# A change to a kernel

A Trainium2 kernel in Tile. Each change is traced through the code before it is run; then its result is given, and at the end why.

## The inputs

From the reference program:

~~~python
D_MODEL = 1024
BATCH = 1
SEQ = 512
DEPTH = 2
CHUNK = 64
Q_BLOCK = 128
N_MIXERS = 2
ATTN_HEADS = 8
ATTN_HEAD_DIM = 64
ATTN_WIDTH = ATTN_HEADS * 2 * ATTN_HEAD_DIM
ROPE_DIM = ATTN_HEAD_DIM // 4
ROPE_THETA = 500000.0
CONV_WIDTH = 3
CONV_CH = D_MODEL
D_FF = -(-8 * D_MODEL // (3 * 256)) * 256
ALPHA = (2 * DEPTH) ** 0.25
BETA = (8 * DEPTH) ** -0.25
N_ATTN_LAYERS = (DEPTH + 1) // 2
N_CONV_LAYERS = DEPTH // 2
LN_EPS = 1e-5
NEG_INF = -1e30
kernel_name = "hybrid_diffattn_shortconv_deepnorm"
_drawn_inputs = setup_inputs
def setup_inputs(seed: int = 0) -> dict:
    key = jax.random.key(seed)
    ks = jax.random.split(key, 18)
    f32 = jnp.float32
    def nrm(k, shape, scale):
        return jax.random.normal(k, shape, f32) * scale
    NA, NC, Dh = N_ATTN_LAYERS, N_CONV_LAYERS, ATTN_HEAD_DIM
    return {
        'x': nrm(ks[0], (BATCH, SEQ, D_MODEL), 1.0),
        'attn_w_qkv': nrm(ks[1], (NA, D_MODEL, 3 * ATTN_WIDTH), D_MODEL ** -0.5),
        'attn_w_o': nrm(ks[2], (NA, ATTN_WIDTH, D_MODEL), ATTN_WIDTH ** -0.5 * BETA),
        'attn_lambda_q1': nrm(ks[3], (NA, Dh), 0.1),
        'attn_lambda_k1': nrm(ks[4], (NA, Dh), 0.1),
        'attn_lambda_q2': nrm(ks[5], (NA, Dh), 0.1),
        'attn_lambda_k2': nrm(ks[6], (NA, Dh), 0.1),
        'attn_subln_g': 1.0 + nrm(ks[7], (NA, 2 * Dh), 0.02),
        'conv_w_in': nrm(ks[8], (NC, D_MODEL, 3 * CONV_CH), D_MODEL ** -0.5),
        'conv_w': nrm(ks[9], (NC, CONV_WIDTH, CONV_CH), CONV_WIDTH ** -0.5),
        'conv_w_out': nrm(ks[10], (NC, CONV_CH, D_MODEL), CONV_CH ** -0.5 * BETA),
        'ffn_w_gate': nrm(ks[11], (DEPTH, D_MODEL, D_FF), D_MODEL ** -0.5),
        'ffn_w_up': nrm(ks[12], (DEPTH, D_MODEL, D_FF), D_MODEL ** -0.5),
        'ffn_w_down': nrm(ks[13], (DEPTH, D_FF, D_MODEL), D_FF ** -0.5 * BETA),
        'ln1_g': 1.0 + nrm(ks[14], (DEPTH, D_MODEL), 0.02),
        'ln1_b': nrm(ks[15], (DEPTH, D_MODEL), 0.02),
        'ln2_g': 1.0 + nrm(ks[16], (DEPTH, D_MODEL), 0.02),
        'ln2_b': nrm(ks[17], (DEPTH, D_MODEL), 0.02),
    }
def setup_inputs(seed=0):
    import zlib
    import numpy as np
    out = dict(_drawn_inputs(seed))
    spreads = {}
    factors = {'attn_lambda_q1': 6.489,
     'attn_lambda_k1': 4.713,
     'attn_lambda_q2': 8.0,
     'attn_subln_g': 8.0}
    for name, (base, spread) in spreads.items():
        noise = np.random.default_rng([zlib.crc32(name.encode()), seed]).standard_normal(out[name].shape)
        drawn = base * np.exp(spread * noise) if base else spread * noise
        out[name] = __import__('jax').numpy.asarray(drawn.astype(out[name].dtype))
    for name, factor in factors.items():
        out[name] = (out[name] * factor).astype(out[name].dtype)
    return out
~~~

## The kernel

This version passes the check below.

~~~python
import math
from contextlib import ExitStack
import numpy as np
import concourse.bass as bass
import concourse.tile as tile
from concourse import mybir
from concourse._compat import with_exitstack
from concourse.masks import make_identity
F32 = mybir.dt.float32
F32R = mybir.dt.float32r
AF = mybir.ActivationFunctionType
ALU = mybir.AluOpType
AX = mybir.AxisListType
P = 128
S = 512
D = 1024
H = 8
DH = 64
DFF = 2816
NT = S // P
KD = D // P
KF = DFF // P
ALPHA = 4.0 ** 0.25
EPS = 1e-5
LAM0 = 0.8 - 0.6 * math.exp(-0.3 * 0)
NEG = -1e30
DOWN_GROUPS = (2, 4, 4, 4, 4, 4)
PROJ_GROUPS = (4, 4)
@with_exitstack
def trunk(ctx: ExitStack, tc: tile.TileContext, t: dict):
    nc = tc.nc
    const = ctx.enter_context(tc.tile_pool(name="const", bufs=1))
    act = ctx.enter_context(tc.tile_pool(name="act", bufs=1))
    wpool = ctx.enter_context(tc.tile_pool(name="wpool", bufs=2))
    work = ctx.enter_context(tc.tile_pool(name="work", bufs=2))
    small = ctx.enter_context(tc.tile_pool(name="small", bufs=6))
    psum = ctx.enter_context(tc.tile_pool(name="psum", bufs=8, space=bass.MemoryType.PSUM))
    def bank(name):
        return psum.tile([P, 512], F32, tag="ps", name=name)
    def split(hi, lo, src, scale=None):
        if scale is None:
            nc.scalar.copy(hi, src)
            nc.vector.tensor_tensor(lo, src, hi.bitcast(F32), op=ALU.subtract)
        else:
            nc.scalar.activation(hi, src, AF.Copy, scale=scale)
            nc.vector.scalar_tensor_tensor(
                lo, src, scale, hi.bitcast(F32), op0=ALU.mult, op1=ALU.subtract
            )
    def weights(src, k, n, name):
        raw = wpool.tile([P, k, n], F32, tag="raw", name=f"raw_{name}")
        nc.sync.dma_start(raw, src)
        hi = wpool.tile([P, k, n], F32R, tag="whi", name=f"whi_{name}")
        lo = wpool.tile([P, k, n], F32R, tag="wlo", name=f"wlo_{name}")
        split(hi, lo, raw)
        return hi, lo
    def mm3(out, lhs, rhs, first, last):
        (lh, ll), (rh, rl) = lhs, rhs
        nc.tensor.matmul(out, lh, rh, start=first, stop=False)
        nc.tensor.matmul(out, lh, rl, start=False, stop=False)
        nc.tensor.matmul(out, ll, rh, start=False, stop=last)
    ident = const.tile([P, P], F32, name="ident")
    make_identity(nc, ident)
    mhalf = const.tile([P, 4], F32, name="mhalf")
    nc.gpsimd.memset(mhalf, -0.5)
    def rsqrt(out, in_):
        nc.gpsimd.tensor_tensor(out, in_, mhalf[:, : out.shape[-1]], op=ALU.pow)
    res = act.tile([P, NT, D], F32, name="res")
    def new_xT(name):
        hi = act.tile([P, KD, S], F32R, tag="xT_hi", name=f"{name}_hi")
        lo = act.tile([P, KD, S], F32R, tag="xT_lo", name=f"{name}_lo")
        return hi, lo
    def load_norm(g, b, name):
        gt = work.tile([P, D], F32, tag="ln_g", name=f"g_{name}", bufs=1)
        bt = work.tile([P, D], F32, tag="ln_b", name=f"b_{name}", bufs=1)
        nc.sync.dma_start(gt, g.partition_broadcast(P))
        nc.sync.dma_start(bt, b.partition_broadcast(P))
        return gt, bt
    def norm_tile(tt, stats, gb, xT, out, name):
        g, b = gb
        r = res[:, tt, :]
        mv = small.tile([P, 2], F32, tag="mv", name=f"mv_{name}_{tt}")
        nc.vector.bn_aggr(mv, stats)
        ve = small.tile([P, 1], F32, tag="ve", name=f"ve_{name}_{tt}")
        nc.vector.tensor_scalar_add(ve, mv[:, 1:2], EPS)
        rstd = small.tile([P, 1], F32, tag="rstd", name=f"rstd_{name}_{tt}")
        rsqrt(rstd, ve)
        nc.vector.scalar_tensor_tensor(r, r, mv[:, 0:1], g, op0=ALU.subtract, op1=ALU.mult)
        for hf in range(2):
            sl = slice(hf * 512, (hf + 1) * 512)
            nc.vector.scalar_tensor_tensor(
                r[:, sl], r[:, sl], rstd, b[:, sl], op0=ALU.mult, op1=ALU.add
            )
            if out is not None:
                nc.sync.dma_start(out[tt * P : (tt + 1) * P, sl], r[:, sl])
                continue
            tp = bank(f"tp_{name}_{tt}_{hf}")
            for j in range(4):
                nc.tensor.transpose(
                    tp[:, j * P : (j + 1) * P], r[:, hf * 512 + j * P : hf * 512 + (j + 1) * P], ident
                )
            ks = slice(hf * 4, hf * 4 + 4)
            ts = slice(tt * P, (tt + 1) * P)
            split(xT[0][:, ks, ts], xT[1][:, ks, ts], tp.rearrange("p (k q) -> p k q", k=4))
    def project_norm(lhs, w, groups, gb, xT, out, name):
        offs = [sum(groups[:i]) for i in range(len(groups))]
        kt_all = sum(groups)
        tail = len(groups) - 2
        stats = [
            small.tile([P, 2, 6], F32, tag="stats", name=f"st_{name}_{tt}") for tt in range(NT)
        ]
        def lhs_of(k, tt):
            ts = slice(tt * P, (tt + 1) * P)
            return lhs[0][:, k, ts], lhs[1][:, k, ts]
        for hf in range(2):
            sl = slice(hf * 512, (hf + 1) * 512)
            ps = [bank(f"o_{name}_{hf}_{tt}") for tt in range(NT)]
            wt = []
            for gi, n in enumerate(groups):
                wg = weights(w[:, hf, offs[gi] : offs[gi] + n, :], n, 512, f"{name}_{hf}_{gi}")
                wt.append(wg)
                if hf == 1 and gi >= tail:
                    continue
                for j in range(n):
                    k = offs[gi] + j
                    for tt in range(NT):
                        mm3(ps[tt], lhs_of(k, tt), (wg[0][:, j, :], wg[1][:, j, :]),
                            k == 0, k == kt_all - 1)
            for tt in range(NT):
                if hf == 1:
                    for gi in range(tail, len(groups)):
                        for j in range(groups[gi]):
                            k = offs[gi] + j
                            mm3(ps[tt], lhs_of(k, tt), (wt[gi][0][:, j, :], wt[gi][1][:, j, :]),
                                k == 0, k == kt_all - 1)
                r = res[:, tt, sl]
                nc.vector.scalar_tensor_tensor(r, r, ALPHA, ps[tt], op0=ALU.mult, op1=ALU.add)
                nc.vector.bn_stats(stats[tt][:, hf, :], r)
                if hf == 1:
                    norm_tile(tt, stats[tt], gb, xT, out, name)
    xT = new_xT("x0")
    with ExitStack() as actx:
        attn = actx.enter_context(tc.tile_pool(name="attn", bufs=1))
        ahead = actx.enter_context(tc.tile_pool(name="ahead", bufs=2))
        v_sb = attn.tile([P, NT, D], F32, name="v_sb")
        oT = (
            attn.tile([P, H, S], F32R, name="oT_hi"),
            attn.tile([P, H, S], F32R, name="oT_lo"),
        )
        tabs = attn.tile([P, 4, S], F32, name="tabs")
        lam4 = attn.tile([P, 4, DH], F32, name="lam4")
        gsub = attn.tile([P, 1], F32, name="gsub")
        for k in range(KD):
            raw = ahead.tile([P, S], F32, tag="sw", name=f"xraw_{k}")
            nc.sync.dma_start(raw, t["xT"][:, k, :])
            split(xT[0][:, k, :], xT[1][:, k, :], raw)
        for ch in range(2):
            ps = [bank(f"v_{ch}_{tt}") for tt in range(NT)]
            for kg in range(4):
                wg = weights(t["wv"][:, ch, 2 * kg : 2 * kg + 2, :], 2, 512, f"v{ch}_{kg}")
                for j in range(2):
                    k = 2 * kg + j
                    for tt in range(NT):
                        ts = slice(tt * P, (tt + 1) * P)
                        mm3(ps[tt], (xT[0][:, k, ts], xT[1][:, k, ts]),
                            (wg[0][:, j, :], wg[1][:, j, :]), k == 0, k == KD - 1)
            for tt in range(NT):
                nc.scalar.copy(v_sb[:, tt, ch * 512 : (ch + 1) * 512], ps[tt])
        nc.sync.dma_start(tabs, t["rope"])
        nc.sync.dma_start(lam4, t["lam"].partition_broadcast(P))
        nc.sync.dma_start(gsub, t["subg"])
        nc.sync.dma_start(res, t["x"].rearrange("(t p) d -> p t d", p=P))
        nc.vector.tensor_scalar_mul(gsub, gsub, 1.0 - LAM0)
        ldot = attn.tile([P, 2], F32, name="ldot")
        lprod = attn.tile([P, 2, DH], F32, name="lprod")
        nc.vector.tensor_tensor(lprod, lam4[:, 0::2, :], lam4[:, 1::2, :], op=ALU.mult)
        nc.vector.reduce_sum(ldot, lprod, axis=AX.X)
        nc.scalar.activation(ldot, ldot, AF.Exp)
        nlam = attn.tile([P, 1], F32, name="nlam")
        nc.vector.tensor_tensor(nlam, ldot[:, 1:2], ldot[:, 0:1], op=ALU.subtract)
        nc.vector.tensor_scalar_add(nlam, nlam, -LAM0)
        swap = [i + 8 if i < 8 else i - 8 if i < 16 else i for i in range(32)]
        def project_qk(h):
            wg = weights(t["wqk"][h], KD, 256, f"qk{h}")
            out = []
            for i, nm in enumerate("qk"):
                ps = bank(f"{nm}_{h}")
                for k in range(KD):
                    cs = slice(i * P, (i + 1) * P)
                    mm3(ps, (wg[0][:, k, cs], wg[1][:, k, cs]),
                        (xT[0][:, k, :], xT[1][:, k, :]), k == 0, k == KD - 1)
                sw = ahead.tile([P, S], F32, tag="sw", name=f"sw_{nm}{h}")
                nc.vector.stream_shuffle(sw, ps, swap)
                rot = ahead.tile([P, S], F32, tag=f"rot{nm}", name=f"rot_{nm}{h}")
                nc.vector.tensor_tensor(rot, ps, tabs[:, 2 * i, :], op=ALU.mult)
                nc.gpsimd.tensor_tensor(sw, sw, tabs[:, 2 * i + 1, :], op=ALU.mult)
                nc.vector.tensor_tensor(rot, rot, sw, op=ALU.add)
                hi = ahead.tile([P, S], F32R, tag=f"hi{nm}", name=f"hi_{nm}{h}")
                lo = ahead.tile([P, S], F32R, tag=f"lo{nm}", name=f"lo_{nm}{h}")
                split(hi, lo, rot)
                out.append((rot, hi, lo))
            return out
        def scores(h, qk):
            (q, q_hi, q_lo), (k, k_hi, k_lo) = qk
            maps = []
            for qt in range(NT):
                n = (qt + 1) * P
                qs = slice(qt * P, (qt + 1) * P)
                ps = [bank(f"s_{h}_{qt}_{c}") for c in range(2)]
                rows = [slice(c * DH, (c + 1) * DH) for c in range(2)]
                if qt == 0:
                    for c in range(2):
                        nc.tensor.matmul(ps[c][:, :n], q[rows[c], qs], k[rows[c], :n], start=True, stop=True)
                else:
                    for step, (a, b) in enumerate(((q_hi, k_hi), (q_hi, k_lo), (q_lo, k_hi))):
                        for c in range(2):
                            nc.tensor.matmul(ps[c][:, :n], a[rows[c], qs], b[rows[c], :n],
                                             start=step == 0, stop=step == 2)
                pr = []
                for c in range(2):
                    nc.vector.memset(ps[c][:DH, n - DH : n], NEG)
                    nm = small.tile([P, 1], F32, tag="nm", name=f"nm_{h}_{qt}_{c}")
                    nc.vector.tensor_reduce(nm, ps[c][:, :n], axis=AX.X, op=ALU.max, negate=True)
                    pc = ahead.tile([P, S], F32, tag=f"p{c}", name=f"p_{h}_{qt}_{c}")
                    sm = small.tile([P, 1], F32, tag="sm", name=f"sm_{h}_{qt}_{c}")
                    nc.scalar.activation(pc[:, :n], ps[c][:, :n], AF.Exp, bias=nm, accum_out=sm)
                    rs = small.tile([P, 1], F32, tag=f"rs{c}", name=f"rs_{h}_{qt}_{c}")
                    nc.vector.reciprocal(rs, sm)
                    pr.append((pc, rs))
                (p0, r0), (p1, r1) = pr
                nc.vector.tensor_scalar(p1[:, :n], p1[:, :n], r1, nlam, op0=ALU.mult, op1=ALU.mult)
                am = ahead.tile([P, S], F32, tag="am", name=f"am_{h}_{qt}", bufs=4)
                nc.vector.scalar_tensor_tensor(am[:, :n], p0[:, :n], r0, p1[:, :n], op0=ALU.mult, op1=ALU.add)
                maps.append(am)
            return maps
        def values(h, maps):
            hs = slice(h * P, (h + 1) * P)
            ops = bank(f"o_{h}")
            for qt in range(NT):
                n = (qt + 1) * P
                tp = bank(f"aT_{h}_{qt}")
                for kb in range(qt + 1):
                    nc.tensor.transpose(tp[:, kb * P : (kb + 1) * P], maps[qt][:, kb * P : (kb + 1) * P], ident)
                aT = ahead.tile([P, S], F32, tag="aT", name=f"aTs_{h}_{qt}")
                if qt % 2:
                    nc.vector.tensor_copy(aT[:, :n], tp[:, :n])
                else:
                    nc.scalar.copy(aT[:, :n], tp[:, :n])
                for kb in range(qt + 1):
                    nc.tensor.matmul(ops[:, qt * P : (qt + 1) * P], aT[:, kb * P : (kb + 1) * P],
                                     v_sb[:, kb, hs], start=kb == 0, stop=kb == qt)
            sq = ahead.tile([P, S], F32, tag="sq", name=f"sq_{h}", bufs=1)
            nc.scalar.activation(sq, ops, AF.Square)
            ms = small.tile([P, NT], F32, tag="ms", name=f"ms_{h}")
            nc.vector.reduce_sum(ms, sq.rearrange("p (t e) -> p t e", t=NT), axis=AX.X)
            nc.vector.tensor_scalar(ms, ms, 1.0 / P, EPS, op0=ALU.mult, op1=ALU.add)
            rr = small.tile([P, NT], F32, tag="rr", name=f"rr_{h}")
            rsqrt(rr, ms)
            on = ahead.tile([P, NT, P], F32, tag="on", name=f"on_{h}", bufs=1)
            nc.vector.tensor_tensor(on, ops.rearrange("p (t e) -> p t e", t=NT),
                                    rr.unsqueeze(2).broadcast_to([P, NT, P]), op=ALU.mult)
            tp = bank(f"oT_{h}")
            for qt in range(NT):
                nc.tensor.transpose(tp[:, qt * P : (qt + 1) * P], on[:, qt, :], ident)
            split(oT[0][:, h, :], oT[1][:, h, :], tp, scale=gsub)
        qk = {}
        maps = {}
        for h in range(H + 2):
            if h < H:
                qk[h] = project_qk(h)
            if 0 <= h - 1 < H:
                maps[h - 1] = scores(h - 1, qk.pop(h - 1))
            if 0 <= h - 2 < H:
                values(h - 2, maps.pop(h - 2))
        gb = load_norm(t["ln1_g"][0:1, :], t["ln1_b"][0:1, :], "a0")
        xT1 = new_xT("x1")
        project_norm(oT, t["wo"], PROJ_GROUPS, gb, xT1, None, "wo")
    def swiglu(i, xT, xT_next, out):
        with ExitStack() as fctx:
            ffn = fctx.enter_context(tc.tile_pool(name=f"ffn{i}", bufs=1))
            fwork = fctx.enter_context(tc.tile_pool(name=f"fwork{i}", bufs=2))
            hT = (
                ffn.tile([P, KF, S], F32R, name=f"hT_hi{i}"),
                ffn.tile([P, KF, S], F32R, name=f"hT_lo{i}"),
            )
            def part(ps, wg, ts):
                for j in range(2):
                    cs = slice(j * P, (j + 1) * P)
                    for k in range(KD):
                        mm3(ps[j][:, ts], (wg[0][:, k, cs], wg[1][:, k, cs]),
                            (xT[0][:, k, ts], xT[1][:, k, ts]), k == 0, k == KD - 1)
            def finish(ft, ps):
                sg = fwork.tile([P, S], F32, tag="sg", name=f"sg{i}_{ft}")
                nc.scalar.activation(sg, ps[0], AF.Silu)
                nc.vector.tensor_tensor(sg, sg, ps[1], op=ALU.mult)
                split(hT[0][:, ft, :], hT[1][:, ft, :], sg)
            lead = 2
            wgs, pss = [], []
            for ft in range(lead):
                wgs.append(weights(t["wgu"][i, ft], KD, 256, f"gu{i}_{ft}"))
                pss.append([bank(f"gu{i}_{ft}_{j}") for j in range(2)])
                part(pss[ft], wgs[ft], slice(0, 256))
            for ft in range(lead):
                part(pss[ft], wgs[ft], slice(256, 512))
                finish(ft, pss[ft])
            for ft in range(lead, KF):
                wg = weights(t["wgu"][i, ft], KD, 256, f"gu{i}_{ft}")
                ps = [bank(f"gu{i}_{ft}_{j}") for j in range(2)]
                part(ps, wg, slice(0, S))
                finish(ft, ps)
            gb = load_norm(t["ln2_g"][i : i + 1, :], t["ln2_b"][i : i + 1, :], f"f{i}")
            project_norm(hT, t["wdn"][i], DOWN_GROUPS, gb, xT_next, out, f"dn{i}")
    xT2 = new_xT("x2")
    swiglu(0, xT1, xT2, None)
    with ExitStack() as cctx:
        cv = cctx.enter_context(tc.tile_pool(name="cv", bufs=1))
        cwork = cctx.enter_context(tc.tile_pool(name="cwork", bufs=2))
        zT = (
            cv.tile([P, KD, S], F32R, name="zT_hi"),
            cv.tile([P, KD, S], F32R, name="zT_lo"),
        )
        wc = cv.tile([P, KD, 3], F32, name="wc")
        nc.sync.dma_start(wc, t["wconv"])
        def cweights(ct):
            return [weights(t["win"][ct][:, 4 * g : 4 * g + 4, :], 4, 384, f"in{ct}_{g}") for g in range(2)]
        def cpart(ps, wgs, ts):
            for k in range(KD):
                wg, j = wgs[k // 4], k % 4
                for i in range(3):
                    cs = slice(i * P, (i + 1) * P)
                    mm3(ps[i][:, ts], (wg[0][:, j, cs], wg[1][:, j, cs]),
                        (xT2[0][:, k, ts], xT2[1][:, k, ts]), k == 0, k == KD - 1)
        def cfinish(ct, ps):
            cg = cwork.tile([P, S], F32, tag="cg", name=f"cg_{ct}")
            nc.scalar.copy(cg, ps[1])
            u = cwork.tile([P, S + 2], F32, tag="u", name=f"u_{ct}")
            nc.gpsimd.memset(u[:, 0:2], 0.0)
            nc.vector.tensor_tensor(u[:, 2:], cg, ps[2], op=ALU.mult)
            y = cwork.tile([P, S], F32, tag="y", name=f"y_{ct}")
            nc.scalar.activation(y, u[:, 0:S], AF.Copy, scale=wc[:, ct, 0:1])
            for j in (1, 2):
                nc.vector.scalar_tensor_tensor(y, u[:, j : j + S], wc[:, ct, j : j + 1], y,
                                               op0=ALU.mult, op1=ALU.add)
            nc.vector.tensor_tensor(y, y, ps[0], op=ALU.mult)
            split(zT[0][:, ct, :], zT[1][:, ct, :], y)
        w0 = cweights(0)
        ps0 = [bank(f"in0_{i}") for i in range(3)]
        cpart(ps0, w0, slice(0, 256))
        cpart(ps0, w0, slice(256, 512))
        cfinish(0, ps0)
        for ct in range(1, KD):
            w = cweights(ct)
            ps = [bank(f"in{ct}_{i}") for i in range(3)]
            cpart(ps, w, slice(0, S))
            cfinish(ct, ps)
        gb = load_norm(t["ln1_g"][1:2, :], t["ln1_b"][1:2, :], "c1")
        xT3 = new_xT("x3")
        project_norm(zT, t["wco"], PROJ_GROUPS, gb, xT3, None, "wco")
    swiglu(1, xT3, None, t["out"])
def _rope():
    pos = np.arange(S, dtype=np.float32)
    inv = np.float32(500000.0) ** (-np.arange(0, 16, 2, dtype=np.float32) / np.float32(16))
    ang = (pos[:, None] * inv[None, :].astype(np.float32)).astype(np.float32)
    cos, sin = np.cos(ang).T, np.sin(ang).T
    c = np.ones((64, S), np.float32)
    s = np.zeros((64, S), np.float32)
    c[:8], c[8:16] = cos, cos
    s[:8], s[8:16] = -sin, sin
    c, s = np.concatenate([c, c]), np.concatenate([s, s])
    k = np.float32(DH ** -0.5)
    return np.ascontiguousarray(np.stack([c * k, s * k, c, s], axis=1).astype(np.float32))
def kernel(**inputs):
    import concourse.bacc as bacc
    from concourse.bass_utils import run_bass_kernel_spmd
    a = {k: np.asarray(v) for k, v in inputs.items()}
    def rows(w):
        return w.reshape(-1, P, w.shape[-1]).transpose(1, 0, 2)
    def halves(w):
        return w.reshape(-1, P, 2, 512).transpose(1, 2, 0, 3)
    qkv = a["attn_w_qkv"][0]
    qk = np.stack([qkv[:, :D].reshape(D, H, P), qkv[:, D : 2 * D].reshape(D, H, P)], axis=2)
    win = a["conv_w_in"][0].reshape(KD, P, 3, KD, P).transpose(3, 1, 0, 2, 4)
    gu = np.stack([a["ffn_w_gate"].reshape(2, KD, P, KF, P), a["ffn_w_up"].reshape(2, KD, P, KF, P)], axis=4)
    arrays = {
        "x": a["x"][0],
        "xT": rows(a["x"][0].T),
        "wv": halves(qkv[:, 2 * D :]),
        "wqk": qk.reshape(KD, P, H, 2 * P).transpose(2, 1, 0, 3),
        "wo": halves(a["attn_w_o"][0]),
        "lam": np.stack([a["attn_lambda_q1"], a["attn_lambda_k1"], a["attn_lambda_q2"], a["attn_lambda_k2"]], axis=1),
        "subg": a["attn_subln_g"][0][:, None],
        "rope": _rope(),
        "win": win.reshape(KD, P, KD, 3 * P),
        "wconv": a["conv_w"][0].reshape(3, KD, P).transpose(2, 1, 0),
        "wco": halves(a["conv_w_out"][0]),
        "wgu": gu.transpose(0, 3, 2, 1, 4, 5).reshape(2, KF, P, KD, 2 * P),
        "wdn": np.stack([halves(a["ffn_w_down"][i]) for i in range(2)]),
        "ln1_g": a["ln1_g"], "ln1_b": a["ln1_b"], "ln2_g": a["ln2_g"], "ln2_b": a["ln2_b"],
    }
    arrays = {f"in_{k}": np.ascontiguousarray(v) for k, v in arrays.items()}
    nc = bacc.Bacc("TRN2", target_bir_lowering=False, num_devices=1, dynamic_dma_scratch_size=1024)
    t = {
        k[3:]: nc.dram_tensor(k, v.shape, mybir.dt.from_np(v.dtype), kind="ExternalInput").ap()
        for k, v in arrays.items()
    }
    t["out"] = nc.dram_tensor("out_y", (S, D), F32, kind="ExternalOutput").ap()
    with tile.TileContext(nc) as tc:
        trunk(tc, t)
    r = run_bass_kernel_spmd(nc, [arrays], core_ids=[0])
    return r.results[0]["out_y"].reshape(1, S, D)
~~~

## The check

Each version is built for the chip and then run in the instruction-level simulator with its race detector on. The run must end, and the outputs must be finite and agree with the reference within bounds. A version can fail by a data race, a semaphore race, a deadlock, NaN or inf, wrong values, a read of memory that it has not written, or a refusal by the build. The simulator fills memory that was never written with NaN and refuses most reads of bytes that still belong to an earlier tile. Tile gives a tile its slot at its first write; tiles of one tag take their slots in the order in which the code first writes them, while other ready work may be reordered; a deadlock over slots is found when the kernel is built. The race detector takes semaphore waits and drains, with what follows from them, as order. Queue order serves between TensorE's matmuls and transposes, except in the row-tile case below; on another engine it does not order a compute instruction's write after an earlier compute instruction's read, whatever the distance. It also counts as data races, when nothing orders them, two engines on one PSUM bank and 32-partition quadrant, reads included; two matmuls from different row tiles of one tiling mode into one bank and quadrant; and two Pool instructions in which different Q7 cores both read or both write the same 16 partitions, the cores being counted from each operand's start partition. A wait on an engine's compute instruction covers its earlier compute instructions. Most reads of SBUF or PSUM bytes last written under another tensor's name are refused, padding included.

## Change 1, to the kernel above

~~~diff
--- before.py
+++ after.py
@@ -84,59 +84,75 @@
         nc.vector.tensor_scalar_add(ve, mv[:, 1:2], EPS)
         rstd = small.tile([P, 1], F32, tag="rstd", name=f"rstd_{name}_{tt}")
         rsqrt(rstd, ve)
-        nc.vector.scalar_tensor_tensor(r, r, mv[:, 0:1], g, op0=ALU.subtract, op1=ALU.mult)
         for hf in range(2):
             sl = slice(hf * 512, (hf + 1) * 512)
+            nc.vector.scalar_tensor_tensor(
+                r[:, sl], r[:, sl], mv[:, 0:1], g[:, sl], op0=ALU.subtract, op1=ALU.mult
+            )
             nc.vector.scalar_tensor_tensor(
                 r[:, sl], r[:, sl], rstd, b[:, sl], op0=ALU.mult, op1=ALU.add
             )
             if out is not None:
                 nc.sync.dma_start(out[tt * P : (tt + 1) * P, sl], r[:, sl])
-                continue
-            tp = bank(f"tp_{name}_{tt}_{hf}")
-            for j in range(4):
-                nc.tensor.transpose(
-                    tp[:, j * P : (j + 1) * P], r[:, hf * 512 + j * P : hf * 512 + (j + 1) * P], ident
-                )
-            ks = slice(hf * 4, hf * 4 + 4)
-            ts = slice(tt * P, (tt + 1) * P)
-            split(xT[0][:, ks, ts], xT[1][:, ks, ts], tp.rearrange("p (k q) -> p k q", k=4))
-    def project_norm(lhs, w, groups, gb, xT, out, name):
+        def turn():
+            for hf in range(2):
+                tp = bank(f"tp_{name}_{tt}_{hf}")
+                for j in range(4):
+                    c = hf * 512 + j * P
+                    nc.tensor.transpose(tp[:, j * P : (j + 1) * P], r[:, c : c + P], ident)
+                ks = slice(hf * 4, hf * 4 + 4)
+                ts = slice(tt * P, (tt + 1) * P)
+                split(xT[0][:, ks, ts], xT[1][:, ks, ts], tp.rearrange("p (k q) -> p k q", k=4))
+        return turn if out is None else (lambda: None)
+    def project_norm(lhs, w, groups, gb, xT, out, name, early=None):
         offs = [sum(groups[:i]) for i in range(len(groups))]
-        kt_all = sum(groups)
+        last = sum(groups) - 1
         tail = len(groups) - 2
         stats = [
             small.tile([P, 2, 6], F32, tag="stats", name=f"st_{name}_{tt}") for tt in range(NT)
         ]
-        def lhs_of(k, tt):
+        turns = []
+        def group(hf, gi):
+            return weights(
+                w[:, hf, offs[gi] : offs[gi] + groups[gi], :], groups[gi], 512, f"{name}_{hf}_{gi}"
+            )
+        def step(ps, wg, gi, j, tt):
+            k = offs[gi] + j
             ts = slice(tt * P, (tt + 1) * P)
-            return lhs[0][:, k, ts], lhs[1][:, k, ts]
-        for hf in range(2):
-            sl = slice(hf * 512, (hf + 1) * 512)
-            ps = [bank(f"o_{name}_{hf}_{tt}") for tt in range(NT)]
-            wt = []
+            mm3(ps[tt], (lhs[0][:, k, ts], lhs[1][:, k, ts]), (wg[0][:, j, :], wg[1][:, j, :]),
+                k == 0, k == last)
+        def residual(ps, hf, tt):
+            r = res[:, tt, hf * 512 : (hf + 1) * 512]
+            nc.vector.scalar_tensor_tensor(r, r, ALPHA, ps[tt], op0=ALU.mult, op1=ALU.add)
+            nc.vector.bn_stats(stats[tt][:, hf, :], r)
+        ps = [bank(f"o_{name}_0_{tt}") for tt in range(NT)]
+        if early is not None:
+            early(ps, group, step)
+        else:
             for gi, n in enumerate(groups):
-                wg = weights(w[:, hf, offs[gi] : offs[gi] + n, :], n, 512, f"{name}_{hf}_{gi}")
-                wt.append(wg)
-                if hf == 1 and gi >= tail:
-                    continue
+                wg = group(0, gi)
                 for j in range(n):
-                    k = offs[gi] + j
                     for tt in range(NT):
-                        mm3(ps[tt], lhs_of(k, tt), (wg[0][:, j, :], wg[1][:, j, :]),
-                            k == 0, k == kt_all - 1)
-            for tt in range(NT):
-                if hf == 1:
-                    for gi in range(tail, len(groups)):
-                        for j in range(groups[gi]):
-                            k = offs[gi] + j
-                            mm3(ps[tt], lhs_of(k, tt), (wt[gi][0][:, j, :], wt[gi][1][:, j, :]),
-                                k == 0, k == kt_all - 1)
-                r = res[:, tt, sl]
-                nc.vector.scalar_tensor_tensor(r, r, ALPHA, ps[tt], op0=ALU.mult, op1=ALU.add)
-                nc.vector.bn_stats(stats[tt][:, hf, :], r)
-                if hf == 1:
-                    norm_tile(tt, stats[tt], gb, xT, out, name)
+                        step(ps, wg, gi, j, tt)
+        for tt in range(NT):
+            residual(ps, 0, tt)
+        ps = [bank(f"o_{name}_1_{tt}") for tt in range(NT)]
+        wt = []
+        for gi, n in enumerate(groups):
+            wt.append(group(1, gi))
+            if gi < tail:
+                for j in range(n):
+                    for tt in range(NT):
+                        step(ps, wt[gi], gi, j, tt)
+        for tt in range(NT):
+            for gi in range(tail, len(groups)):
+                for j in range(groups[gi]):
+                    step(ps, wt[gi], gi, j, tt)
+            if turns:
+                turns[-1]()
+            residual(ps, 1, tt)
+            turns.append(norm_tile(tt, stats[tt], gb, xT, out, name))
+        return turns[-1]
     xT = new_xT("x0")
     with ExitStack() as actx:
         attn = actx.enter_context(tc.tile_pool(name="attn", bufs=1))
@@ -149,105 +165,128 @@
         tabs = attn.tile([P, 4, S], F32, name="tabs")
         lam4 = attn.tile([P, 4, DH], F32, name="lam4")
         gsub = attn.tile([P, 1], F32, name="gsub")
+        ldot = attn.tile([P, 2], F32, name="ldot")
+        lprod = attn.tile([P, 2, DH], F32, name="lprod")
+        nlam = attn.tile([P, 1], F32, name="nlam")
         for k in range(KD):
             raw = ahead.tile([P, S], F32, tag="sw", name=f"xraw_{k}")
             nc.sync.dma_start(raw, t["xT"][:, k, :])
             split(xT[0][:, k, :], xT[1][:, k, :], raw)
-        for ch in range(2):
-            ps = [bank(f"v_{ch}_{tt}") for tt in range(NT)]
-            for kg in range(4):
-                wg = weights(t["wv"][:, ch, 2 * kg : 2 * kg + 2, :], 2, 512, f"v{ch}_{kg}")
-                for j in range(2):
-                    k = 2 * kg + j
-                    for tt in range(NT):
-                        ts = slice(tt * P, (tt + 1) * P)
-                        mm3(ps[tt], (xT[0][:, k, ts], xT[1][:, k, ts]),
-                            (wg[0][:, j, :], wg[1][:, j, :]), k == 0, k == KD - 1)
-            for tt in range(NT):
-                nc.scalar.copy(v_sb[:, tt, ch * 512 : (ch + 1) * 512], ps[tt])
-        nc.sync.dma_start(tabs, t["rope"])
-        nc.sync.dma_start(lam4, t["lam"].partition_broadcast(P))
-        nc.sync.dma_start(gsub, t["subg"])
-        nc.sync.dma_start(res, t["x"].rearrange("(t p) d -> p t d", p=P))
-        nc.vector.tensor_scalar_mul(gsub, gsub, 1.0 - LAM0)
-        ldot = attn.tile([P, 2], F32, name="ldot")
-        lprod = attn.tile([P, 2, DH], F32, name="lprod")
-        nc.vector.tensor_tensor(lprod, lam4[:, 0::2, :], lam4[:, 1::2, :], op=ALU.mult)
-        nc.vector.reduce_sum(ldot, lprod, axis=AX.X)
-        nc.scalar.activation(ldot, ldot, AF.Exp)
-        nlam = attn.tile([P, 1], F32, name="nlam")
-        nc.vector.tensor_tensor(nlam, ldot[:, 1:2], ldot[:, 0:1], op=ALU.subtract)
-        nc.vector.tensor_scalar_add(nlam, nlam, -LAM0)
+            if k == 0:
+                first = [weights(t["wqk"][0][:, 0:2, :], 2, 256, "qk0_0")]
+            elif k % 2 == 0:
+                first.append(weights(t["wqk"][0][:, k : k + 2, :], 2, 256, f"qk0_{k // 2}"))
+        def consts():
+            nc.sync.dma_start(tabs, t["rope"])
+            nc.sync.dma_start(lam4, t["lam"].partition_broadcast(P))
+            nc.sync.dma_start(gsub, t["subg"])
+            nc.sync.dma_start(res, t["x"].rearrange("(t p) d -> p t d", p=P))
+            nc.vector.tensor_scalar_mul(gsub, gsub, 1.0 - LAM0)
+            nc.vector.tensor_tensor(lprod, lam4[:, 0::2, :], lam4[:, 1::2, :], op=ALU.mult)
+            nc.vector.reduce_sum(ldot, lprod, axis=AX.X)
+            nc.scalar.activation(ldot, ldot, AF.Exp)
+            nc.vector.tensor_tensor(nlam, ldot[:, 1:2], ldot[:, 0:1], op=ALU.subtract)
+            nc.vector.tensor_scalar_add(nlam, nlam, -LAM0)
         swap = [i + 8 if i < 8 else i - 8 if i < 16 else i for i in range(32)]
+        qk = {h: {} for h in range(H)}
+        maps = {h: [None] * NT for h in range(H)}
+        heads = {}
+        def rotate(h, i, ps):
+            nm = "qk"[i]
+            sw = ahead.tile([P, S], F32, tag="sw", name=f"sw_{nm}{h}")
+            nc.vector.stream_shuffle(sw, ps, swap)
+            rot = ahead.tile([P, S], F32, tag=f"rot{nm}", name=f"rot_{nm}{h}")
+            nc.vector.tensor_tensor(rot, ps, tabs[:, 2 * i, :], op=ALU.mult)
+            nc.gpsimd.tensor_tensor(sw, sw, tabs[:, 2 * i + 1, :], op=ALU.mult)
+            nc.vector.tensor_tensor(rot, rot, sw, op=ALU.add)
+            hi = ahead.tile([P, S], F32R, tag=f"hi{nm}", name=f"hi_{nm}{h}")
+            lo = ahead.tile([P, S], F32R, tag=f"lo{nm}", name=f"lo_{nm}{h}")
+            split(hi, lo, rot)
+            qk[h][nm] = (rot, hi, lo)
         def project_qk(h):
-            wg = weights(t["wqk"][h], KD, 256, f"qk{h}")
-            out = []
-            for i, nm in enumerate("qk"):
-                ps = bank(f"{nm}_{h}")
-                for k in range(KD):
-                    cs = slice(i * P, (i + 1) * P)
-                    mm3(ps, (wg[0][:, k, cs], wg[1][:, k, cs]),
+            state = {}
+            def part(i, kp):
+                if h == 0:
+                    state["w"] = first[kp]
+                elif (i, kp) == (1, 0):
+                    state["w"] = weights(t["wqk"][h], KD, 256, f"qk{h}")
+                if kp == 0:
+                    state["ps", i] = bank(f"{'qk'[i]}_{h}")
+                ps, wg = state["ps", i], state["w"]
+                cs = slice(i * P, (i + 1) * P)
+                for k in (2 * kp, 2 * kp + 1):
+                    j = k % 2 if h == 0 else k
+                    mm3(ps, (wg[0][:, j, cs], wg[1][:, j, cs]),
                         (xT[0][:, k, :], xT[1][:, k, :]), k == 0, k == KD - 1)
-                sw = ahead.tile([P, S], F32, tag="sw", name=f"sw_{nm}{h}")
-                nc.vector.stream_shuffle(sw, ps, swap)
-                rot = ahead.tile([P, S], F32, tag=f"rot{nm}", name=f"rot_{nm}{h}")
-                nc.vector.tensor_tensor(rot, ps, tabs[:, 2 * i, :], op=ALU.mult)
-                nc.gpsimd.tensor_tensor(sw, sw, tabs[:, 2 * i + 1, :], op=ALU.mult)
-                nc.vector.tensor_tensor(rot, rot, sw, op=ALU.add)
-                hi = ahead.tile([P, S], F32R, tag=f"hi{nm}", name=f"hi_{nm}{h}")
-                lo = ahead.tile([P, S], F32R, tag=f"lo{nm}", name=f"lo_{nm}{h}")
-                split(hi, lo, rot)
-                out.append((rot, hi, lo))
-            return out
-        def scores(h, qk):
-            (q, q_hi, q_lo), (k, k_hi, k_lo) = qk
-            maps = []
-            for qt in range(NT):
-                n = (qt + 1) * P
-                qs = slice(qt * P, (qt + 1) * P)
-                ps = [bank(f"s_{h}_{qt}_{c}") for c in range(2)]
-                rows = [slice(c * DH, (c + 1) * DH) for c in range(2)]
-                if qt == 0:
+                if kp == 3:
+                    rotate(h, i, ps)
+            order = [(i, kp) for kp in range(4) for i in (1, 0)] if h == 0 else [
+                (i, kp) for i in (1, 0) for kp in range(4)]
+            return [lambda i=i, kp=kp: part(i, kp) for i, kp in order]
+        def project_v(pair, th):
+            state = {}
+            def part(u, half):
+                tt = 2 * th + u
+                if (u, half) == (0, 0):
+                    state["ps"] = bank(f"v_{pair}_{th}")
+                    if th == 0:
+                        heads[pair] = weights(t["wv"][pair], KD, 256, f"v{pair}")
+                ps, wg = state["ps"], heads[pair]
+                ts = slice(tt * P, (tt + 1) * P)
+                for k in range(4 * half, 4 * half + 4):
+                    mm3(ps[:, u * 256 : (u + 1) * 256], (xT[0][:, k, ts], xT[1][:, k, ts]),
+                        (wg[0][:, k, :], wg[1][:, k, :]), k == 0, k == KD - 1)
+                if (u, half) == (1, 1):
+                    nc.scalar.copy(v_sb[:, 2 * th : 2 * th + 2, pair * 256 : (pair + 1) * 256],
+                                   ps.rearrange("p (t e) -> p t e", t=2))
+            return [lambda u=u, half=half: part(u, half) for u in range(2) for half in range(2)]
+        def scores(h, qt):
+            (q, q_hi, q_lo), (k, k_hi, k_lo) = qk[h]["q"], qk[h]["k"]
+            n = (qt + 1) * P
+            qs = slice(qt * P, (qt + 1) * P)
+            ps = [bank(f"s_{h}_{qt}_{c}") for c in range(2)]
+            rows = [slice(c * DH, (c + 1) * DH) for c in range(2)]
+            if qt == 0:
+                for c in range(2):
+                    nc.tensor.matmul(ps[c][:, :n], q[rows[c], qs], k[rows[c], :n], start=True, stop=True)
+            else:
+                for step, (a, b) in enumerate(((q_hi, k_hi), (q_hi, k_lo), (q_lo, k_hi))):
                     for c in range(2):
-                        nc.tensor.matmul(ps[c][:, :n], q[rows[c], qs], k[rows[c], :n], start=True, stop=True)
-                else:
-                    for step, (a, b) in enumerate(((q_hi, k_hi), (q_hi, k_lo), (q_lo, k_hi))):
-                        for c in range(2):
-                            nc.tensor.matmul(ps[c][:, :n], a[rows[c], qs], b[rows[c], :n],
-                                             start=step == 0, stop=step == 2)
-                pr = []
-                for c in range(2):
-                    nc.vector.memset(ps[c][:DH, n - DH : n], NEG)
-                    nm = small.tile([P, 1], F32, tag="nm", name=f"nm_{h}_{qt}_{c}")
-                    nc.vector.tensor_reduce(nm, ps[c][:, :n], axis=AX.X, op=ALU.max, negate=True)
-                    pc = ahead.tile([P, S], F32, tag=f"p{c}", name=f"p_{h}_{qt}_{c}")
-                    sm = small.tile([P, 1], F32, tag="sm", name=f"sm_{h}_{qt}_{c}")
-                    nc.scalar.activation(pc[:, :n], ps[c][:, :n], AF.Exp, bias=nm, accum_out=sm)
-                    rs = small.tile([P, 1], F32, tag=f"rs{c}", name=f"rs_{h}_{qt}_{c}")
-                    nc.vector.reciprocal(rs, sm)
-                    pr.append((pc, rs))
-                (p0, r0), (p1, r1) = pr
-                nc.vector.tensor_scalar(p1[:, :n], p1[:, :n], r1, nlam, op0=ALU.mult, op1=ALU.mult)
-                am = ahead.tile([P, S], F32, tag="am", name=f"am_{h}_{qt}", bufs=4)
-                nc.vector.scalar_tensor_tensor(am[:, :n], p0[:, :n], r0, p1[:, :n], op0=ALU.mult, op1=ALU.add)
-                maps.append(am)
-            return maps
-        def values(h, maps):
-            hs = slice(h * P, (h + 1) * P)
-            ops = bank(f"o_{h}")
-            for qt in range(NT):
-                n = (qt + 1) * P
-                tp = bank(f"aT_{h}_{qt}")
-                for kb in range(qt + 1):
-                    nc.tensor.transpose(tp[:, kb * P : (kb + 1) * P], maps[qt][:, kb * P : (kb + 1) * P], ident)
-                aT = ahead.tile([P, S], F32, tag="aT", name=f"aTs_{h}_{qt}")
-                if qt % 2:
-                    nc.vector.tensor_copy(aT[:, :n], tp[:, :n])
-                else:
-                    nc.scalar.copy(aT[:, :n], tp[:, :n])
-                for kb in range(qt + 1):
-                    nc.tensor.matmul(ops[:, qt * P : (qt + 1) * P], aT[:, kb * P : (kb + 1) * P],
-                                     v_sb[:, kb, hs], start=kb == 0, stop=kb == qt)
+                        nc.tensor.matmul(ps[c][:, :n], a[rows[c], qs], b[rows[c], :n],
+                                         start=step == 0, stop=step == 2)
+            pr = []
+            for c in range(2):
+                nc.vector.memset(ps[c][:DH, n - DH : n], NEG)
+                nm = small.tile([P, 1], F32, tag="nm", name=f"nm_{h}_{qt}_{c}")
+                nc.vector.tensor_reduce(nm, ps[c][:, :n], axis=AX.X, op=ALU.max, negate=True)
+                pc = ahead.tile([P, S], F32, tag=f"p{c}", name=f"p_{h}_{qt}_{c}")
+                sm = small.tile([P, 1], F32, tag="sm", name=f"sm_{h}_{qt}_{c}")
+                nc.scalar.activation(pc[:, :n], ps[c][:, :n], AF.Exp, bias=nm, accum_out=sm)
+                rs = small.tile([P, 1], F32, tag=f"rs{c}", name=f"rs_{h}_{qt}_{c}")
+                nc.vector.reciprocal(rs, sm)
+                pr.append((pc, rs))
+            (p0, r0), (p1, r1) = pr
+            nc.vector.tensor_scalar(p1[:, :n], p1[:, :n], r1, nlam, op0=ALU.mult, op1=ALU.mult)
+            am = ahead.tile([P, S], F32, tag="am", name=f"am_{h}_{qt}", bufs=3)
+            nc.vector.scalar_tensor_tensor(am[:, :n], p0[:, :n], r0, p1[:, :n], op0=ALU.mult, op1=ALU.add)
+            maps[h][qt] = am
+        def turn_map(h, qt):
+            n = (qt + 1) * P
+            tp = bank(f"aT_{h}_{qt}")
+            for kb in range(qt + 1):
+                nc.tensor.transpose(tp[:, kb * P : (kb + 1) * P], maps[h][qt][:, kb * P : (kb + 1) * P], ident)
+            aT = ahead.tile([P, S], F32, tag="aT", name=f"aTs_{h}_{qt}")
+            nc.scalar.copy(aT[:, :n], tp[:, :n])
+            maps[h][qt] = aT
+        def values(h, qt):
+            if qt == 0:
+                heads["o", h] = bank(f"o_{h}")
+            ops = heads["o", h]
+            for kb in range(qt + 1):
+                nc.tensor.matmul(ops[:, qt * P : (qt + 1) * P], maps[h][qt][:, kb * P : (kb + 1) * P],
+                                 v_sb[:, kb, h * P : (h + 1) * P], start=kb == 0, stop=kb == qt)
+            if qt < NT - 1:
+                return
             sq = ahead.tile([P, S], F32, tag="sq", name=f"sq_{h}", bufs=1)
             nc.scalar.activation(sq, ops, AF.Square)
             ms = small.tile([P, NT], F32, tag="ms", name=f"ms_{h}")
@@ -258,23 +297,54 @@
             on = ahead.tile([P, NT, P], F32, tag="on", name=f"on_{h}", bufs=1)
             nc.vector.tensor_tensor(on, ops.rearrange("p (t e) -> p t e", t=NT),
                                     rr.unsqueeze(2).broadcast_to([P, NT, P]), op=ALU.mult)
+            heads["n", h] = on
+        def turn_head(h):
             tp = bank(f"oT_{h}")
             for qt in range(NT):
-                nc.tensor.transpose(tp[:, qt * P : (qt + 1) * P], on[:, qt, :], ident)
+                nc.tensor.transpose(tp[:, qt * P : (qt + 1) * P], heads["n", h][:, qt, :], ident)
             split(oT[0][:, h, :], oT[1][:, h, :], tp, scale=gsub)
-        qk = {}
-        maps = {}
-        for h in range(H + 2):
-            if h < H:
-                qk[h] = project_qk(h)
-            if 0 <= h - 1 < H:
-                maps[h - 1] = scores(h - 1, qk.pop(h - 1))
-            if 0 <= h - 2 < H:
-                values(h - 2, maps.pop(h - 2))
+        def attend(h):
+            steps = {i: [] for i in range(14)}
+            for qt, i in zip(range(NT), (0, 1, 2, 3)):
+                steps[i].append(lambda qt=qt: scores(h, qt))
+            for qt, i in zip(range(NT), (4, 5, 7, 9)):
+                steps[i].append(lambda qt=qt: turn_map(h, qt))
+            for qt, i in zip(range(NT), (6, 7, 9, 11)):
+                steps[i].append(lambda qt=qt: values(h, qt))
+            return steps
+        v_of = [[(0, 0), (0, 1)], [(1, 0)], [(1, 1)], [(2, 0)], [(2, 1)], [(3, 0)], [(3, 1)], []]
+        for h in range(H):
+            parts = project_qk(h)
+            for pair, th in v_of[h]:
+                parts += project_v(pair, th)
+            steps = attend(h - 1) if h else {}
+            for i, part in enumerate(parts):
+                part()
+                if h == 0 and i == 3:
+                    consts()
+                for j in range(14):
+                    if min(j * len(parts) // 12, len(parts) - 1) == i:
+                        for f in steps.get(j, ()):
+                            f()
+                if i == 2 and h >= 2:
+                    turn_head(h - 2)
+        def early(ps, group, step):
+            steps = attend(H - 1)
+            wgs = [group(0, 0), group(0, 1)]
+            parts = [(h, th) for h in range(H) for th in range(2)]
+            for i, (h, th) in enumerate(parts):
+                if i == 14:
+                    turn_head(H - 1)
+                for tt in (2 * th, 2 * th + 1):
+                    step(ps, wgs[h // 4], h // 4, h % 4, tt)
+                for f in steps.get(i, ()):
+                    f()
+                if i == 2:
+                    turn_head(H - 2)
         gb = load_norm(t["ln1_g"][0:1, :], t["ln1_b"][0:1, :], "a0")
         xT1 = new_xT("x1")
-        project_norm(oT, t["wo"], PROJ_GROUPS, gb, xT1, None, "wo")
-    def swiglu(i, xT, xT_next, out):
+        turn = project_norm(oT, t["wo"], PROJ_GROUPS, gb, xT1, None, "wo", early)
+    def swiglu(i, xT, turn, xT_next, out):
         with ExitStack() as fctx:
             ffn = fctx.enter_context(tc.tile_pool(name=f"ffn{i}", bufs=1))
             fwork = fctx.enter_context(tc.tile_pool(name=f"fwork{i}", bufs=2))
@@ -299,6 +369,8 @@
                 wgs.append(weights(t["wgu"][i, ft], KD, 256, f"gu{i}_{ft}"))
                 pss.append([bank(f"gu{i}_{ft}_{j}") for j in range(2)])
                 part(pss[ft], wgs[ft], slice(0, 256))
+                if ft == 0:
+                    turn()
             for ft in range(lead):
                 part(pss[ft], wgs[ft], slice(256, 512))
                 finish(ft, pss[ft])
@@ -308,9 +380,9 @@
                 part(ps, wg, slice(0, S))
                 finish(ft, ps)
             gb = load_norm(t["ln2_g"][i : i + 1, :], t["ln2_b"][i : i + 1, :], f"f{i}")
-            project_norm(hT, t["wdn"][i], DOWN_GROUPS, gb, xT_next, out, f"dn{i}")
+            return project_norm(hT, t["wdn"][i], DOWN_GROUPS, gb, xT_next, out, f"dn{i}")
     xT2 = new_xT("x2")
-    swiglu(0, xT1, xT2, None)
+    turn = swiglu(0, xT1, turn, xT2, None)
     with ExitStack() as cctx:
         cv = cctx.enter_context(tc.tile_pool(name="cv", bufs=1))
         cwork = cctx.enter_context(tc.tile_pool(name="cwork", bufs=2))
@@ -345,6 +417,7 @@
         w0 = cweights(0)
         ps0 = [bank(f"in0_{i}") for i in range(3)]
         cpart(ps0, w0, slice(0, 256))
+        turn()
         cpart(ps0, w0, slice(256, 512))
         cfinish(0, ps0)
         for ct in range(1, KD):
@@ -354,8 +427,8 @@
             cfinish(ct, ps)
         gb = load_norm(t["ln1_g"][1:2, :], t["ln1_b"][1:2, :], "c1")
         xT3 = new_xT("x3")
-        project_norm(zT, t["wco"], PROJ_GROUPS, gb, xT3, None, "wco")
-    swiglu(1, xT3, None, t["out"])
+        turn = project_norm(zT, t["wco"], PROJ_GROUPS, gb, xT3, None, "wco")
+    swiglu(1, xT3, turn, None, t["out"])
 def _rope():
     pos = np.arange(S, dtype=np.float32)
     inv = np.float32(500000.0) ** (-np.arange(0, 16, 2, dtype=np.float32) / np.float32(16))
@@ -383,7 +456,7 @@
     arrays = {
         "x": a["x"][0],
         "xT": rows(a["x"][0].T),
-        "wv": halves(qkv[:, 2 * D :]),
+        "wv": qkv[:, 2 * D :].reshape(KD, P, 4, 2 * P).transpose(2, 1, 0, 3),
         "wqk": qk.reshape(KD, P, H, 2 * P).transpose(2, 1, 0, 3),
         "wo": halves(a["attn_w_o"][0]),
         "lam": np.stack([a["attn_lambda_q1"], a["attn_lambda_k1"], a["attn_lambda_q2"], a["attn_lambda_k2"]], axis=1),
~~~

### Trace

1. The diff, in order.
   - `norm_tile`: the subtract/multiply is split per 512-column half. The transposes move into a returned closure `turn`, using "ps" banks `tp_*` and `xT`.
   - `project_norm`: helpers `group`, `step` and `residual`, an optional `early`, and turns run one tile late.
   - Attention: `ldot`, `lprod` and `nlam` are allocated earlier. `first` holds four small qk weight tiles (tags raw/whi/wlo, bufs=2). `consts` becomes a function.
   - `project_qk` runs in parts. `project_v` works per head pair, two row tiles in one bank. `scores`, `turn_map` and `values` work per qt. Tag "am" goes from 4 to 3 bufs, and `aT` is always copied on ScalarE. `turn_head` is separate.
   - A new schedule loop and `early` for head 7.
   - `swiglu` and conv call the pending `turn`; `wv` is relaid on the host.

2. `norm_tile` halves. For hf=0, `r[:, 0:512]` gets (r-mean)*g, then *rstd+b; hf=1 does columns 512-1023. The operations are elementwise, and `mv` and `rstd` come from full-row stats finished beforehand. `g[:, sl]` and `b[:, sl]` match the same columns. The values are unchanged.

3. Does a deferred turn run before its xT columns are read? In `project_norm`, tt=1 calls the turn of tile 0, tt=2 that of tile 1 and tt=3 that of tile 2; tile 3's is returned. In `swiglu`, `part(pss[0], wgs[0], slice(0, 256))` reads tiles 0 and 1 only, then `turn()` writes columns 384-511, and `slice(256, 512)` is read later. Conv does the same between its two `cpart` calls. For `out` not None the closure is a no-op. The closure binds `r`, `tt`, `name` and `xT` of its own call; `res`, `ident` and `xT` live in `const`/`act`, which outlive `actx` and `fctx`. Every column has a writer before its reader.

4. PSUM at those points: `gu0` 2 banks, turn 2, `gu1` 2, six of eight. Conv: 3+2. In hf=1 of `project_norm`: 4 accumulators plus 2 for a turn, and hf=0 banks are freed by `residual`. All fit.

5. `first`: four tiles with two slots. Does qk0_2's first write deadlock? It needs qk0_0 released. That tile's readers are parts (1,0) and (0,0), which need only xT k=0,1 and banks k_0, q_0, the first two of tag "ps". None waits for qk0_2. xraw tiles (tag "sw", 2 slots) free on their own splits. So TensorE runs the kp=0 parts, the slot frees, and qk0_2 follows; qk0_3 likewise after kp=1. The order `(i, kp) for kp in range(4) for i in (1, 0)` releases tile by tile, so no cycle forms. Operand index `j = k % 2` suits a 2-deep tile.

6. Later weights, two slots:
   - v0 follows qk0_3, with both halves used in h=0.
   - h=1: qk1, then v1 (th=0).
   - h=2: qk2 takes qk1's slot while v1 waits for th=1 at the end of h=2.
   - h=3: qk3 in qk2's slot, then v2 in v1's. h=4: qk4 in qk3's.
   - h=5, 6: v3 beside qk6. h=7: qk7.
   - `early` then takes two wo groups as qk6/v3 and qk7 end.
   
   There are never three live tiles. Each is at most 8 KiB per partition (8*256*4 or 4*512*4), as before, and "am" shrinks, so space does not grow.

7. v values. `wv` reshaped (KD,P,4,256) and transposed to (4,P,KD,256) gives pair columns 256*pair. The bank holds u=0 in columns 0-255 and u=1 in 256-511. The u=0 group ends (k=7) before u=1's start. A `first_mm` matmul clears bits, not data, over the whole bank on the quadrants it writes, as the Trainium skill's PSUM page says, so u=0's finished sums survive. The copy writes `v_sb[:, 2*th:2*th+2, ...]` in matching shape. Readers: head 0 in h=1 and head 1 in h=2 need pair 0 (h=0); head 2 in h=3 needs pair 1 (h=1, 2); head 4 in h=5 needs pair 2 (h=3, 4); head 6 in h=7 needs pair 3 (h=5, 6). All are written earlier.

8. "am" with 3 slots: scores write am_0..am_3 at steps 0..3, and `turn_map` 0 comes at step 4. Does am_3 block its own releaser? am_3 needs am_0 freed by the aT_0 transposes, which need a bank after s_3's pair (and q_h at part 4). The s_3 banks free on the Exp reads, whose `p` slots (2) come from am_1's read; q_h frees on rotation. None needs am_3. aT_0's own SBUF slot comes from the preceding head's `values`. The cycle does not close.

9. "aT", 2 slots: aT_0 at step 4, aT_1 at 5; values 0 at 6; step 7 is turn_map 2 then values 1; step 9 is turn_map 3 then values 2; values 3 at 11. aT_2 takes aT_0's slot, aT_3 takes aT_1's. With h=7 (8 parts), `j * 8 // 12` sends steps 0,1 to part 0, 3,4 to part 2 and 11 to part 7, so order holds. With 12 parts it is one step each.

10. Bank o_h: four column groups in sequence, each finished before the next start, read after qt=3. During h it coexists with q, a v bank and aT: under eight.

11. `on`, bufs=1: on_{h-1} is written at step 11 of loop h; `turn_head(h-2)` at i=2 frees on_{h-2} before. Heads 0-5 turn in h=2..7, head 6 at i=2 of `early`, head 7 at i=14 before its steps. `early` reads oT head 6 at i=12 and head 7 at i=14, 15. Each is written in time.

12. `early` banks: four accumulators live throughout, plus an s pair, then o_7 plus aT or oT. Seven at most need be held together, and the s pairs drain on their own. Each accumulator has its own bank, with start at k=0 and stop at k=7.

13. `consts` runs at i=3 of h=0; `rotate` first reads `tabs` at i=6. `nlam`, `gsub` and `res` are read later. rot/hi/lo tags have 2 slots: head h's are written in loop h, and head h-2's last reader was in loop h-1.

14. New engine uses: ScalarE copies PSUM to SBUF for `aT`, legal. The row-tiled score matmuls (c=0,1) keep separate banks, and bank reuse passes through reader waits that Tile makes.

15. Forecast: no fault was found. The riskiest access is the third `first` weight tile (with am_3 next); the kp-major order `for kp in range(4) for i in (1, 0)` frees its slot without needing it. The change is expected to pass.

Verdict before the run: it passes the check (chance of passing: 87 in 100).

### Result

The version passed the check.

## Why change 1 passed

A near version read memory that it had not written, or went out of bounds:

~~~text
RuntimeError: Attempt to read data for sbuf tensor tabs_92 (id: 14) accessed memory that's uninitialized
~~~

From that version to this one:

~~~diff
--- before.py
+++ after.py
@@ -313,13 +313,18 @@
                 steps[i].append(lambda qt=qt: values(h, qt))
             return steps
+        v_of = [[(0, 0), (0, 1)], [(1, 0)], [(1, 1)], [(2, 0)], [(2, 1)], [(3, 0)], [(3, 1)], []]
         for h in range(H):
-            parts = project_qk(h) + project_v(h // 2, h % 2)
+            parts = project_qk(h)
+            for pair, th in v_of[h]:
+                parts += project_v(pair, th)
             steps = attend(h - 1) if h else {}
             for i, part in enumerate(parts):
                 part()
-                if h == 0 and i == 7:
+                if h == 0 and i == 3:
                     consts()
-                for f in steps.get(i, ()):
-                    f()
+                for j in range(14):
+                    if min(j * len(parts) // 12, len(parts) - 1) == i:
+                        for f in steps.get(j, ()):
+                            f()
                 if i == 2 and h >= 2:
                     turn_head(h - 2)
~~~

The place most easily broken is a read traced before its writer. In loop h=0 the parts run k, q for each `kp`. Part 6 is `(1, 3)` and part 7 is `(0, 3)`. `rotate` at part 6 is therefore the first reader of `tabs`. The line `if h == 0 and i == 3:` runs `consts()`, with its `nc.sync.dma_start(tabs, t["rope"])`, before that.

The near version had `i == 7`, so `rotate` of k read `tabs` while its load still stood later in the code. The message names `tabs_92` as uninitialized. It does not name the reader, which is likely a multiply by `tabs[:, 2 * i, :]` or `tabs[:, 2 * i + 1, :]` for k of head 0. The rule comes from the stated check: a version can fail by a read of memory that it has not written. Tile orders conflicting accesses as the code traces them, so a later write cannot serve an earlier read.

The other changed lines close a second ordering fault. With `project_v(h // 2, h % 2)`, pair 0's second half was copied at part 11 of h=1, yet `values(0, 2)` at step 9 read `v_sb` row tile 2 (not run, since `tabs` failed first). `v_of` finishes each pair one loop before its even head's values. Uneven part counts then need the `min(j * len(parts) // 12, len(parts) - 1)` mapping, which places all steps even with the 8 parts of h=7.

On a chip. No chip run of this version is shown, and a pass in the simulator leaves that open.

The trace in hindsight. The forecast was right. Step 13 decided the near version's point: `consts` at i=3, first `tabs` reader at i=6. Steps 7 and 9 closed the other two changed pieces, the v halves and the step mapping; recounted, steps 0,1 fall on part 0, 3,4 on part 2 and 11 on part 7.

Step 8 is false in one aside, "and q_h at part 4". The bank of q precedes aT_0 only in loops h=1 to 6, which have 12 parts. At h=7 step 4 falls on part 2, before q's bank, and `early` has no q. The conclusion stands.

The pass settles the slot doubts of steps 5, 6, 8 and 9 and the bank count of step 12 for this build. Step 15 named the weight slots as riskiest rather than `tabs`.

To carry over. When a loop is cut into interleaved parts, number the parts and check that each table load and each produced half is traced before its first reader. Check also that a step schedule still lands in loops with fewer parts.
